# A change to a kernel

A Trainium2 kernel in Tile. Each change is traced through the code before it is run; then its result is given, and at the end why.

## The inputs

From the reference program:

~~~python
D_MODEL = 1024
BATCH = 1
SEQ = 512
DEPTH = 1
HEAD_DIM = 64
RWKV_HEADS = 4
RWKV_N = 64
RWKV_W = RWKV_HEADS * RWKV_N
RWKV_DECAY_RANK = 64
RWKV_AAA_RANK = 64
RWKV_GATE_RANK = 128
RWKV_LN_EPS = 64e-5
MLSTM_HEADS = 4
MLSTM_DV = 64
MLSTM_DK = 32
MLSTM_W = MLSTM_HEADS * MLSTM_DV
MLSTM_CONV = 4
MLSTM_CHUNK = 64
GATE_SOFTCAP = 15.0
SWA_Q_HEADS = 4
SWA_KV_HEADS = 2
SWA_WINDOW = 128
SWA_W = SWA_Q_HEADS * HEAD_DIM
SWA_KV_W = SWA_KV_HEADS * HEAD_DIM
FOX_HEADS = 4
FOX_W = FOX_HEADS * HEAD_DIM
ATTN_BLOCK = 128
REL_BUCKETS = 32
REL_MAX_DIST = 128
D_FF = 2816
FFN_CONV = 3
NORM_EPS = 1e-6
RWKV_SPLITS = (RWKV_W, RWKV_W, RWKV_W, RWKV_DECAY_RANK, RWKV_AAA_RANK, RWKV_GATE_RANK)
MLSTM_SPLITS = (2 * MLSTM_HEADS * MLSTM_DK, MLSTM_W, MLSTM_W, MLSTM_HEADS, MLSTM_HEADS)
SWA_SPLITS = (SWA_W, SWA_KV_W, SWA_KV_W)
FOX_SPLITS = (FOX_W, FOX_W, FOX_W, FOX_HEADS)
GROUP_SPLITS = (sum(RWKV_SPLITS), sum(MLSTM_SPLITS), sum(SWA_SPLITS), sum(FOX_SPLITS))
CHUNK = 64
def setup_inputs(seed=0):
    out = dict(first_inputs(seed))
    for name, value in second_inputs(seed + 1).items():
        if name != "x":
            out[name + "_2"] = value
    return out
def setup_inputs(seed=0):
    import zlib
    import numpy as np
    out = dict(_drawn_inputs(seed))
    spreads = {}
    factors = {'rwkv_w_up': 3.314,
     'rwkv_ln_b': 5.078,
     'mlstm_conv_b': 2.866,
     'mlstm_b_i': 8.0,
     'swa_sinks': 8.0,
     'ffn_conv_b': 4.006,
     'ffn1_norm_2': 8.0,
     'mix_norm_2': 3.45,
     'b_a_2': 61.751,
     'gla_out_norm_2': 64.0,
     'ffn2_norm_2': 31.92,
     'final_norm_2': 7.455}
    for name, (base, spread) in spreads.items():
        noise = np.random.default_rng([zlib.crc32(name.encode()), seed]).standard_normal(out[name].shape)
        drawn = base * np.exp(spread * noise) if base else spread * noise
        out[name] = jnp.asarray(drawn.astype(out[name].dtype))
    for name, factor in factors.items():
        out[name] = (out[name] * factor).astype(out[name].dtype)
    return out
~~~

## The kernel

This version passes the check below. Parts that the changes do not touch are left out, as marked.

~~~python
import math
from contextlib import ExitStack
import numpy as np
import concourse.bass as bass
import concourse.tile as tile
from concourse import mybir
F32 = mybir.dt.float32
F32R = mybir.dt.float32r
AF = mybir.ActivationFunctionType
ALU = mybir.AluOpType
AX = mybir.AxisListType
PSUM = bass.MemoryType.PSUM
P = 128
T = 512
DM = 1024
KD = DM // P
DFF = 2816
MF = DFF // P
EPS = 1e-6
ALL, LEFT, RIGHT = slice(0, T), slice(0, T // 2), slice(T // 2, T)
class Core:
    def __init__(self, tc, ctx, params, consts, bytes_, pcol, ccol, bcol):
        self.tc, self.nc = tc, tc.nc
        nc = tc.nc
        self.pcol, self.ccol, self.bcol = pcol, ccol, bcol
        pool = lambda name, bufs, space=None: ctx.enter_context(
            tc.tile_pool(name=name, bufs=bufs, **({"space": space} if space else {})))
        self.cp = pool("cp", 1)
        self.wst = pool("wst", 3)
        self.whi = pool("whi", 2)
        self.wlo = pool("wlo", 2)
        self.tmp = pool("tmp", 2)
        self.acc = pool("acc", 2, PSUM)
        self.par = self.cp.tile([P, params.shape[1]], F32, tag="par", name="par")
        nc.scalar.dma_start(self.par, params)
        self.con = self.cp.tile([P, consts.shape[1]], F32, tag="con", name="con")
        nc.scalar.dma_start(self.con, consts)
        self.byt = self.cp.tile([P, bytes_.shape[1]], mybir.dt.uint8, tag="byt", name="byt")
        self.x = self.cp.tile([P, KD, T], F32, tag="x", name="x")
        self.hh = self.cp.tile([P, KD, T], F32R, tag="hh", name="hh")
        self.hl = self.cp.tile([P, KD, T], F32R, tag="hl", name="hl")
    def load_bytes(self, bytes_, tp):
        n = bytes_.shape[1]
        for i, tag in enumerate("EH"):
            cols = slice(i * n // 2, (i + 1) * n // 2)
            t = tp.tile([P, n // 2], tag)
            self.nc.gpsimd.dma_start(t, bytes_[:, cols])
            self.nc.scalar.copy(self.byt[:, cols], t)
    def pc(self, name, i=0, n=1):
        o = self.pcol[name] + i
        return self.par[:, o:o + n]
    def cc(self, name):
        o, n = self.ccol[name]
        return self.con[:, o:o + n]
    def bc(self, name):
        o, n = self.bcol[name]
        return self.byt[:, o:o + n]
    def chunk_sums(self, out, x):
        self.nc.vector.tensor_tensor_scan(out, self.bc("reset"), x, 0.0, op0=ALU.mult, op1=ALU.add)
    def psum(self, name="acc"):
        return self.acc.tile([P, T], F32, tag="acc", name=name)
    def split(self, hi, lo, src, eng="act"):
        nc = self.nc
        if eng == "act":
            nc.scalar.copy(hi, src)
        else:
            nc.vector.tensor_copy(hi, src)
        nc.vector.tensor_sub(lo, src, hi.bitcast(F32))
    def stage(self, src):
        n = src.shape[1]
        st = self.wst.tile([P, 1024], F32, tag="st", name="st")[:, :n]
        self.nc.sync.dma_start(st, src)
        return st
    def load_split(self, hi, lo, src):
        self.split(hi, lo, self.stage(src).rearrange("p (a b) -> p a b", b=hi.shape[2]))
    def weights(self, src, hold=None):
        nc = self.nc
        n = src.shape[1]
        st = self.stage(src)
        if hold is None:
            hi = self.whi.tile([P, 1024], F32R, tag="hi", name="hi")[:, :n]
            lo = self.wlo.tile([P, 1024], F32R, tag="lo", name="lo")[:, :n]
            self.split(hi, lo, st)
            return lambda i: (hi[:, i * P:(i + 1) * P], lo[:, i * P:(i + 1) * P])
        for q in range(0, n, 512):
            r = slice(0, min(512, n - q))
            self.split(hold[q // 512][:, r], hold[2 + q // 512][:, r], st[:, q:min(q + 512, n)])
        c = lambda i: slice(i % 4 * P, i % 4 * P + P)
        return lambda i: (hold[i // 4][:, c(i)], hold[2 + i // 4][:, c(i)])
    def mm3(self, ps, w, act, i, start, stop):
        nc = self.nc
        (wh, wl), (ah, al) = w(i), act(i)
        nc.tensor.matmul(ps, wh, ah, start=start, stop=False)
        nc.tensor.matmul(ps, wl, ah, start=False, stop=False)
        nc.tensor.matmul(ps, wh, al, start=False, stop=stop)
    def mm(self, ps, w, act, order, start=True, stop=True):
        for n, i in enumerate(order):
            self.mm3(ps, w, act, i, start and n == 0, stop and n == len(order) - 1)
    def h_act(self, cols=slice(0, T)):
        return lambda i: (self.hh[:, i, cols], self.hl[:, i, cols])
    def rsqrt_cols(self, y, v):
        V, i32 = self.nc.vector, mybir.dt.int32
        t = self.tmp.tile([P, 16], F32, tag="rsq_t", name="rsq_t")[:, :v.shape[1]]
        V.tensor_scalar(t.bitcast(i32), v.bitcast(i32), 1, None, op0=ALU.logical_shift_right)
        V.tensor_scalar(y.bitcast(i32), t.bitcast(i32), -1.0, float(0x5F3759DF),
                        op0=ALU.mult, op1=ALU.add)
        for _ in range(3):
            V.scalar_tensor_tensor(t, y, -0.5, y, op0=ALU.mult, op1=ALU.mult)
            V.tensor_mul(t, t, v)
            V.scalar_tensor_tensor(y, t, 1.5, y, op0=ALU.add, op1=ALU.mult)
    def squares(self, a, src, first, cols=ALL, eng=None):
        nc = self.nc
        if first:
            nc.scalar.activation(a[:, cols], src, AF.Square)
            return
        s = self.tmp.tile([P, T], F32, tag="rms_sq", name="rms_sq")
        nc.scalar.activation(s[:, cols], src, AF.Square)
        (eng or nc.vector).tensor_add(a[:, cols], a[:, cols], s[:, cols])
    def rms(self, r, a, cols=ALL, psum=None):
        nc, psum = self.nc, psum or self.psum
        j0, j1 = cols.start // P, cols.stop // P
        n = j1 - j0
        pc = psum("rms_pc")
        for j in range(j0, j1):
            nc.tensor.matmul(pc[:, j - j0:j - j0 + 1], a[:, j * P:(j + 1) * P],
                             self.cc("ones")[:, 0:1], start=True, stop=True)
        v = self.tmp.tile([P, 4], F32, tag="rms_v", name="rms_v")[:, 0:n]
        nc.vector.tensor_scalar(v, pc[:, 0:n], 1.0 / DM, EPS, op0=ALU.mult, op1=ALU.add)
        rc = self.tmp.tile([P, 4], F32, tag="rms_rc", name="rms_rc")[:, 0:n]
        self.rsqrt_cols(rc, v)
        pb = psum("rms_pb")
        for j in range(n):
            nc.tensor.matmul(pb[:, j * P:(j + 1) * P], rc[:, j:j + 1].to_broadcast([P, P]),
                             self.cc("ident"), start=True, stop=True)
        if r is None:
            return pb[:, 0:n * P]
        nc.scalar.copy(r[:, cols], pb[:, 0:n * P])
    def new_r(self):
        self.r = self.tmp.tile([P, T], F32, tag="rms_r", name="rms_r", bufs=1)
        return self.r
    def new_a(self):
        return self.tmp.tile([P, T], F32, tag="rms_acc", name="rms_acc", bufs=1)
    def head_rsqrt(self, psum, sq, nh, mul, add, low=None, more=None):
        nc = self.nc
        n = len(sq)
        pick = self.cc("hsel") if nh == 2 else self.cc("ones")[:, 0:1]
        pc = psum("hr_pc")
        for j in range(4):
# ... lines 149 to 155 left out
        v = self.tmp.tile([P, 16], F32, tag="hr_v", name="hr_v")[:, :4 * n * nh]
        if low is None:
            nc.vector.tensor_scalar(v, pc[:, :4 * n * nh], mul, add, op0=ALU.mult, op1=ALU.add)
        else:
            nc.vector.tensor_scalar_max(v, pc[:, :4 * n * nh], low)
        rc = self.tmp.tile([P, 16], F32, tag="hr_rc", name="hr_rc")[:, :4 * n * nh]
        self.rsqrt_cols(rc, v)
        w = P // nh
        for i in range(n):
            pb = psum("hr_pb")
            for j in range(4):
                for a in range(nh):
                    o = (j * n + i) * nh + a
                    nc.tensor.matmul(pb[a * w:(a + 1) * w, j * P:(j + 1) * P],
                                     rc[:, o:o + 1].to_broadcast([P, w]),
                                     self.cc("ident"), start=True, stop=True)
            yield pb
    def prenorm_tile(self, gname, m, cols=ALL):
        nc = self.nc
        g = self.pc(gname, m)
        nc.scalar.activation(self.hh[:, m, cols], self.x[:, m, cols], AF.Copy, scale=g)
        nc.vector.scalar_tensor_tensor(self.hl[:, m, cols], self.x[:, m, cols], g,
                                       self.hh[:, m, cols].bitcast(F32),
                                       op0=ALU.mult, op1=ALU.subtract)
    def prenorm_half(self, gname):
        def between(cols):
            for m in range(KD):
                self.prenorm_tile(gname, m, cols)
        return between
    def prenorm(self, gname, psum=None):
        a = self.new_a()
        for m in range(KD):
            self.prenorm_tile(gname, m)
        for m in range(KD):
            self.squares(a, self.x[:, m, :], m == 0)
        self.rms(self.new_r(), a, psum=psum)
    def project(self, w_ap, idx, psum=None):
        w = self.weights(w_ap[idx])
        ps = (psum or self.psum)("proj")
        self.mm(ps, w, self.h_act(), range(KD))
        return ps
class Segment:
    def __init__(self, c, ctx, name):
        self.c = c
        pool = lambda n, **k: ctx.enter_context(c.tc.tile_pool(name=name + n, bufs=1, **k))
        self.sp = pool("s")
        self.pp = ctx.enter_context(c.tc.tile_pool(name=name + "p", bufs=6, space=PSUM))
        self.turn = 0
    def psum(self, name="ps"):
        return self.pp.tile([P, T], F32, tag="ps", name=name)
    def slot(self, tag, dtype=F32):
        return self.sp.tile([P, T], dtype, tag=tag, name=tag)
    def small(self, tag, shape):
        return self.sp.tile(shape, F32, tag=tag, name=tag)
    def scratch(self, n=T):
        self.turn = (self.turn + 1) % 8
        return self.sp.tile([P, T + 2], F32, tag=f"t{self.turn}", name="t")[:, 0:n]
    def hold(self, tags):
        return [self.slot(t, F32R) for t in tags]
    def post(self, m, ps, cols, gname):
        c = self.c
        if m == 0:
            self.yt, self.a = [None] * KD, c.new_a()
        if cols.start == 0:
            self.yt[m] = self.slot(f"{self.ytag}{m}")
        c.nc.scalar.activation(self.yt[m][:, cols], ps[:, cols], AF.Copy, scale=c.pc(gname, m))
        c.squares(self.a, ps[:, cols], m == 0, cols)
    def residual(self, cols, gnext):
        c = self.c
        V = c.nc.vector
        r = c.rms(None, self.a, cols)
        for m in range(KD):
            t, x = self.yt[m][:, cols], c.x[:, m, cols]
            V.tensor_mul(t, t, r)
            V.tensor_add(x, x, t)
            c.prenorm_tile(gnext, m, cols)
    def next_rms(self, cols=ALL):
        c = self.c
        self.a = c.new_a()
        for m in range(KD):
            c.squares(self.a, c.x[:, m, cols], m == 0, cols, c.nc.gpsimd)
        c.rms(c.new_r(), self.a, cols)
    LEAD_HOLD = [[], [], [f"h{q}" for q in range(4)]]
    def lead_weights(self, w_up, idx, holds=LEAD_HOLD):
        return [self.c.weights(w_up[i], self.hold(h) if h else None) for i, h in zip(idx, holds)]
    def lead(self, w_up, idx, ws, more):
        c = self.c
        tiles = [(w, self.psum()) for w in ws]
        for cols in (LEFT, RIGHT):
            for k in range(KD):
                for w, ps in tiles:
                    c.mm3(ps[:, cols], w, c.h_act(cols), k, k == 0, k == KD - 1)
        res = {i: ps for i, (w, ps) in zip(idx, tiles)}
        res.update((i, c.project(w_up, i, self.psum)) for i in more)
        self.next_rms()
        return res
    def out_proj(self, w_out, act, order, holds, emit, between, after, started={}):
        c = self.c
        ws = {}
# ... lines 255 to 267 left out
        for cols in (LEFT, RIGHT):
# ... lines 269 to 273 left out
    def up(self, w_up, gate, ready):
        c = self.c
        V = c.nc.vector
# ... lines 277 to 286 left out
    CHUNKS = ((0, 8), (8, 16), (16, 22))
    def f_act(self, k0, cols):
        return lambda i: (self.fh[k0 + i][:, cols], self.fl[k0 + i][:, cols])
    def down_weights(self, w_down, m, n):
        k0, k1 = self.CHUNKS[n]
        return self.c.weights(w_down[m][:, k0 * P:k1 * P])
    def down_tile(self, w_down, m, ps, cols, ws=()):
        for n, (k0, k1) in enumerate(self.CHUNKS):
            w = ws[n] if n < len(ws) else self.down_weights(w_down, m, n)
            self.c.mm(ps[:, cols], w, self.f_act(k0, cols), range(k1 - k0), n == 0, n == 2)
    def held(self, w_down, m):
        c = self.c
        res = []
        for n in range(2):
            h, l = (t[:, 4 * n:4 * n + 4, RIGHT] for t in (c.hh, c.hl))
            c.load_split(h, l, w_down[m][:, 8 * n * P:8 * (n + 1) * P])
            res.append(lambda i, n=n: tuple(
                t[:, 4 * n + i // 2, T // 2 + i % 2 * P:T // 2 + (i % 2 + 1) * P]
                for t in (c.hh, c.hl)))
        k0, k1 = self.CHUNKS[2]
        res.append(c.weights(w_down[m][:, k0 * P:k1 * P], self.hold([f"h{q}" for q in range(4)])))
        return res
    def down(self, w_down, emit, between, after=lambda: None):
# ... lines 310 to 329 left out
def conv_gate(c, sg):
    nc = c.nc
    def gate(m, ps):
        g = sg.scratch(T + 2)
        nc.gpsimd.memset(g[:, 0:2], 0.0)
        nc.vector.tensor_mul(g[:, 2:T + 2], ps, c.r)
        s = sg.scratch()
        nc.scalar.activation(s, g[:, 0:T], AF.Copy, scale=c.pc("ffn_conv_w", m))
        for j in (1, 2):
            nc.vector.scalar_tensor_tensor(s, g[:, j:T + j], c.pc("ffn_conv_w", j * MF + m), s,
                                           op0=ALU.mult, op1=ALU.add)
        nc.scalar.activation(s, s, AF.Gelu_apprx_tanh, bias=c.pc("ffn_conv_b", m))
        return s
    return gate
def silu_gate(c, sg):
    def gate(m, ps):
        g = sg.scratch()
        c.nc.vector.tensor_mul(g, ps, c.r)
        c.nc.scalar.activation(g, g, AF.Silu)
        return g
    return gate
def add_half(c):
    def emit(m, ps, cols):
        x = c.x[:, m, cols]
        c.nc.vector.scalar_tensor_tensor(x, ps[:, cols], 0.5, x, op0=ALU.mult, op1=ALU.add)
    return emit
class Rwkv:
    def __init__(self, c, ctx, w_in, up, dram):
        self.c, self.w_in, self.up, self.dram = c, w_in, up, dram
        pool = lambda name, bufs, **k: ctx.enter_context(
            c.tc.tile_pool(name=name, bufs=bufs, **k))
        self.t1, self.t2 = pool("rw1", 1), pool("rw2", 2)
        self.psm = pool("rwps", 2, space=PSUM)
        self.psc = pool("rwpc", 1, space=PSUM)
        self.st = None
    def psum(self, name="ps"):
        return self.psm.tile([P, T], F32, tag="ps", name=name)
    def cpsum(self, name):
        return self.psc.tile([P, T], F32, tag="pc", name=name)
    def full(self, tag):
        return self.t1.tile([P, T], F32, tag=tag, name=tag)
    def work(self):
        return self.t2.tile([P, T + 1], F32, tag="w", name="w", bufs=8)
    def prepare(self, load):
        c = self.c
        nc, V, A, PE = c.nc, c.nc.vector, c.nc.scalar, c.nc.tensor
        psum, full = self.psum, self.full
        one_mu = self.t1.tile([P, 8], F32, tag="one_mu", name="one_mu")
        V.tensor_scalar(one_mu, c.pc("rwkv_mu", 0, 8), -1.0, 1.0, op0=ALU.mult, op1=ALU.add)
        one_ka = self.t1.tile([P, 2], F32, tag="one_ka", name="one_ka")
        V.tensor_scalar(one_ka, c.pc("rwkv_k_a", 0, 2), -1.0, 1.0, op0=ALU.mult, op1=ALU.add)
        z = [None] * 8
        for i in (6, 2, 3, 0, 1, 4, 5, 7):
            ps = c.project(self.w_in, i, psum if i in (3, 0) else None)
            zp = self.work()
            nc.gpsimd.memset(zp[:, 0:1], 0.0)
            V.tensor_mul(zp[:, 1:T + 1], ps, c.r)
            z[i] = c.x[:, i, :]
            t = self.work()[:, 0:T]
            A.activation(t, zp[:, 1:T + 1], AF.Copy, scale=one_mu[:, i:i + 1])
            V.scalar_tensor_tensor(z[i], zp[:, 0:T], c.pc("rwkv_mu", i), t,
                                   op0=ALU.mult, op1=ALU.add)
        load()
        A.activation(z[6][0:64, :], z[6][0:64, :], AF.Tanh)
        K0 = math.exp(-0.5)
        ar, sg, aa, kk, eb, sq = [], [], [], [], [], []
        for p in range(2):
            pw = psum("pw")
            PE.matmul(pw, self.up[0:64, p * P:(p + 1) * P], z[6][0:64, :], start=True, stop=True)
            ar.append(self.t1.tile([P, 2, T], F32, tag=f"ar{p}", name=f"ar{p}"))
            sg.append(ar[p][:, 0, :])
            A.activation(sg[p], pw, AF.Sigmoid, bias=c.pc("rwkv_w0", p))
            pa = psum("pa")
            PE.matmul(pa, self.up[64:128, p * P:(p + 1) * P], z[6][64:128, :], start=True, stop=True)
            aa.append(full(f"a{p}"))
            A.activation(aa[p], pa, AF.Sigmoid, bias=c.pc("rwkv_a0", p))
            kk.append(full(f"kk{p}"))
            V.tensor_scalar_mul(kk[p], z[2 + p], c.pc("rwkv_k_k", p))
            sq.append(self.work()[:, 0:T])
            A.activation(sq[p], kk[p], AF.Square)
        A.activation(z[7], z[7], AF.Sigmoid)
        kn = list(c.head_rsqrt(psum, sq, 2, 1.0, 0.0, low=1e-24))
        self.dec = self.t1.tile([P, 2, 8], F32, tag="dec", name="dec")
        for p in range(2):
            cs = self.work()[:, 0:T]
            c.chunk_sums(cs, sg[p])
            eb.append(ar[p][:, 1, :])
            A.activation(eb[p], cs, AF.Exp, scale=-K0)
            V.tensor_copy(self.dec[:, p, :], eb[p].rearrange("p (a b) -> p a b", b=64)[:, :, 63])
            V.tensor_mul(kk[p], kk[p], kn[p])
            V.tensor_sub(sg[p], cs, sg[p])
            A.activation(sg[p], sg[p], AF.Exp, scale=-K0)
            V.scalar_tensor_tensor(sg[p], kk[p], -1.0, sg[p], op0=ALU.mult, op1=ALU.mult)
            A.activation(cs, cs, AF.Exp, scale=K0)
            V.tensor_mul(kk[p], kk[p], aa[p])
            V.tensor_mul(kk[p], kk[p], cs)
            V.tensor_scalar(aa[p], aa[p], c.pc("rwkv_k_a", p), one_ka[:, p:p + 1],
                            op0=ALU.mult, op1=ALU.add)
            V.tensor_mul(aa[p], aa[p], z[2 + p])
            V.tensor_mul(eb[p], eb[p], z[p])
            V.tensor_mul(z[p], z[p], aa[p])
            V.tensor_mul(aa[p], aa[p], cs)
            brk = self.t1.tile([P, P], F32, tag="brk", name="brk")
            V.tensor_scalar_mul(brk, c.cc("bones"), c.pc("rwkv_r_k", p))
            pb = psum("pb")
            PE.matmul(pb, brk, z[p], start=True, stop=True)
            V.tensor_mul(z[p], pb, z[4 + p])
        self.ar, self.al, self.be, self.ka, self.rh, self.z = ar, sg, kk, aa, eb, z
        self.y = [z[6], z[2]]
        self.blocks = {}
        self.invert()
        self.pm = [[self.work()[:, 0:384].rearrange("p (a b) -> p a b", a=3) for _ in range(4)]
                   for _ in range(2)]
        self.xs = [self.t1.tile([P, 256], F32, tag=f"xs{p}", name=f"xs{p}") for p in range(2)]
        for t in self.pm[0] + self.pm[1] + self.xs:
            nc.gpsimd.memset(t, 0.0)
    def invert(self):
        c = self.c
        nc, V, A, PE = c.nc, c.nc.vector, c.nc.scalar, c.nc.tensor
        self.lt = self.t1.tile([P, 4, 2, 2, P], F32, tag="lt", name="lt")
# ... lines 450 to 463 left out
        down = self.dram.tile([8, 16 * 256], F32, tag="inv1", name="inv1")
# ... lines 465 to 480 left out
        self.inv = self.dram.tile([8, 4, 4 * 512], F32, tag="inv2", name="inv2")
        nc.gpsimd.dma_start(self.inv.rearrange("b j (s e) -> (b j s) e", s=4), inv)
    def local(self, j):
        c = self.c
        nc, V, A, PE = c.nc, c.nc.vector, c.nc.scalar, c.nc.tensor
        psum = self.psum
        tj = slice(j * P, (j + 1) * P)
        tile_ = lambda shape, tag, n=2: self.t2.tile(shape, F32, tag=tag, name=tag, bufs=n)
# ... lines 489 to 563 left out
    def chain(self, j):
        c = self.c
        nc, V, A, PE = c.nc, c.nc.vector, c.nc.scalar, c.nc.tensor
        tok, pm, zw = self.blocks.pop(j)
        if self.st is None:
            self.st = self.t2.tile([P, 2, P], F32, tag="st", name="st", bufs=3)
            nc.gpsimd.memset(self.st, 0.0)
        us = [self.t2.tile([P, P], F32, tag=f"u{p}", name=f"u{p}", bufs=1) for p in range(2)]
        before = []
        for ch in range(2):
# ... lines 574 to 581 left out
            sn = self.t2.tile([P, 2, P], F32, tag="st", name="st", bufs=3)
# ... lines 583 to 587 left out
            for p in range(2):
                V.scalar_tensor_tensor(sn[:, p, :], sn[:, p, :],
                                       self.dec[:, p, 2 * j + ch:2 * j + ch + 1], c.cc("bones"),
                                       op0=ALU.mult, op1=ALU.mult)
            self.st = sn
        py = self.cpsum("py")
        for p in range(2):
            for ch in range(2):
                t0 = j * P + 64 * ch
                PE.matmul(py[:, p * P + 64 * ch:p * P + 64 * ch + 64], before[ch][:, p, :],
                          self.rh[p][:, t0:t0 + 64], start=p == 0 and ch == 0, stop=False)
            for q, src in ((0, us[p]), (2, tok[p][:, 3, :])):
                for h in range(2):
                    PE.matmul(py[64 * h:64 * h + 64, p * P:(p + 1) * P], src[:, 64 * h:64 * h + 64],
                              pm[2 * p + h][:, q, :], start=False,
                              stop=p == 1 and q == 2)
        for p in range(2):
            A.copy(self.y[p][:, j * P:(j + 1) * P], py[:, p * P:(p + 1) * P])
    def steps(self):
        for j in range(4):
            yield from self.local(j)
            yield
            if j > 0:
                self.chain(j - 1)
                yield
        self.chain(3)
        yield
        self.finish()
        yield
    def finish(self):
        c = self.c
        nc, V, A, PE = c.nc, c.nc.vector, c.nc.scalar, c.nc.tensor
        sq, y = [], self.y
        for p in range(2):
            pmn = self.psum("pmn")
            PE.matmul(pmn, c.cc("bones"), y[p], start=True, stop=True)
            V.scalar_tensor_tensor(y[p], pmn, -1.0 / 64, y[p], op0=ALU.mult, op1=ALU.add)
            sq.append(self.work()[:, 0:T])
            A.activation(sq[p], y[p], AF.Square)
        for p, rs in enumerate(c.head_rsqrt(self.psum, sq, 2, 1.0 / 64, 64e-5)):
            V.tensor_mul(y[p], y[p], rs)
            V.tensor_scalar(y[p], y[p], c.pc("rwkv_ln_w", p), c.pc("rwkv_ln_b", p),
                            op0=ALU.mult, op1=ALU.add)
            V.tensor_add(y[p], y[p], self.z[p])
            pg = self.psum("pg")
            PE.matmul(pg, c.gup[:, p * P:(p + 1) * P], self.z[7], start=True, stop=True)
            V.tensor_mul(y[p], y[p], pg)
class Mixers:
    def __init__(self, c, ctx, w_in, spare):
        self.c, self.w_in = c, w_in
        pool = lambda name, bufs, **k: ctx.enter_context(
            c.tc.tile_pool(name=name, bufs=bufs, **k))
        self.mp = pool("mx", 1)
        self.psm = pool("mxps", 3, space=PSUM)
        self.b = spare
        self.half = self.mp.tile([P, 256], mybir.dt.bfloat16, tag="half", name="half")
        for i, n in enumerate(("ident", "above")):
            c.nc.gpsimd.tensor_copy(self.half[:, i * P:(i + 1) * P], c.cc(n))
        self.yb = [self.tile([P, T], f"yb{p}") for p in range(2)]
        self.yc = [self.tile([P, T], f"yc{p}") for p in range(2)]
    def psum(self, name="ps"):
        return self.psm.tile([P, T], F32, tag="ps", name=name)
    def tile(self, shape, tag, bufs=1):
        return self.mp.tile(shape, F32, tag=tag, name=tag, bufs=bufs)
    def scratch(self):
        return self.tile([P, T + 3], "g", 2)[:, 0:T]
    def values(self, n):
        c = self.c
        ps = c.project(self.w_in, n)
        t = self.scratch()
        c.nc.vector.tensor_mul(t, ps, c.r)
        pt = self.psum("pt")
        for j in range(4):
            c.nc.tensor.transpose(pt[:, j * P:(j + 1) * P], t[:, j * P:(j + 1) * P], c.cc("ident"))
        return pt.rearrange("p (a b) -> p a b", a=4)
    def gates(self):
        c = self.c
        V, A, PE = c.nc.vector, c.nc.scalar, c.nc.tensor
        ps = c.project(self.w_in, 19)
        u, th, b = self.scratch(), self.scratch(), self.b
        V.tensor_mul(u, ps, c.r)
        V.tensor_scalar(u, u, c.pc("gate_b"), None, op0=ALU.add)
        A.activation(th, u, AF.Tanh, scale=1.0 / 15.0)
        V.tensor_scalar(th, th, c.cc("is_cap"), 15.0, op0=ALU.mult, op1=ALU.mult)
        V.scalar_tensor_tensor(u, u, c.cc("not_cap"), th, op0=ALU.mult, op1=ALU.add)
        A.activation(th, u, AF.Abs)
        A.activation(th, th, AF.Exp, scale=-1.0)
        A.activation(th, th, AF.Ln, bias=1.0)
        V.scalar_tensor_tensor(th, u, 0.0, th, op0=ALU.min, op1=ALU.subtract)
        V.tensor_tensor_scan(b, c.cc("ones")[:, 0:1].to_broadcast([P, T]), th, 0.0,
                             op0=ALU.mult, op1=ALU.add)
        R = 97
        pe = self.psum("pe")[0:R, :]
        PE.matmul(pe, c.cc("ident")[:, 2:2 + R], u, start=True, stop=True)
        pb = self.psum("pb")[0:R, :]
        PE.matmul(pb, c.cc("ident")[:, 1:1 + R], b, start=True, stop=True)
        e, self.guard, self.top = th[0:R, :], self.tile([P, T], "A"), self.tile([P, T], "B")
        guard = self.guard[0:R, :]
        A.copy(guard, pb)
        V.tensor_sub(e, pe, guard)
        V.tensor_tensor_scan(self.top[0:R, :], e, e, 0.0, op0=ALU.max, op1=ALU.max)
        V.tensor_add(guard, guard, self.top[0:R, :])
        A.activation(guard, guard, AF.Exp, scale=-1.0)
        pc = self.psum("pc")
# ... lines 692 to 694 left out
        self.e = self.tile([P, 16], "e")
        V.tensor_copy(self.e, pc[:, 0:16])
    def mlstm_inputs(self):
        c = self.c
        nc, V, A = c.nc, c.nc.vector, c.nc.scalar
        self.qk = []
        for n in range(2):
            ps = c.project(self.w_in, 8 + n)
            zp = self.tile([P, T + 3], "g", 2)
            nc.gpsimd.memset(zp[:, 0:3], 0.0)
            V.tensor_mul(zp[:, 3:T + 3], ps, c.r)
            t = self.tile([P, T], "CD"[n])
# ... lines 707 to 712 left out
        self.mv = self.tile([P, 4, 2, 192], "E")
# ... lines 714 to 718 left out
        self.den = self.tile([P, T], "F")
        nc.gpsimd.memset(self.den, 0.0)
    def mlstm_head(self, h):
        c = self.c
        V, A, PE = c.nc.vector, c.nc.scalar, c.nc.tensor
# ... lines 724 to 729 left out
        dg = self.tile([P, 4, P], "G")
        V.tensor_add(dg, four(pm), c.cc("below").unsqueeze(1).to_broadcast([P, 4, P]))
        ex = self.tile([P, 1280], "H")
# ... lines 733 to 756 left out
    def mlstm_finish(self):
        c = self.c
        V, A = c.nc.vector, c.nc.scalar
# ... lines 760 to 773 left out
    def window_bias(self, scr, rel, hot):
        nc = self.c.nc
        rl = self.tile([33, 4], "rl")
        nc.gpsimd.memset(rl, 1.0)
        nc.gpsimd.dma_start(rl[0:32, :], rel)
        ht = self.tile([P, T], "F")[0:33, 0:383]
        nc.gpsimd.dma_start(ht, hot)
        ps = self.psum()
        nc.tensor.matmul(ps[0:4, 0:383], rl, ht, start=True, stop=True)
        row = self.tile([P, T], "A")[0:4, 0:383]
# ... lines 784 to 787 left out
    def window_inputs(self, scr):
        c = self.c
        V, A = c.nc.vector, c.nc.scalar
        self.bias = self.tile([P, 4, 256], "swb")
# ... lines 792 to 795 left out
        for n, f in ((12, 0.125), (13, 0.125), (14, 1.0)):
            ps = c.project(self.w_in, n)
            self.sq.append(self.tile([P, T], f"sw{n}"))
            V.scalar_tensor_tensor(self.sq[-1], ps, f, c.r, op0=ALU.mult, op1=ALU.mult)
        self.sv = self.tile([P, T], "C").rearrange("p (a b) -> p a b", a=4)
        A.copy(self.sv, self.values(24))
    def window_block(self, j):
        c = self.c
        V, A, PE = c.nc.vector, c.nc.scalar, c.nc.tensor
        k0 = P if j == 0 else 0
        tj = slice(j * P, (j + 1) * P)
        sv = self.tile([P, 1280], "H")[:, 0:1024].rearrange("p (a b c) -> p a b c", a=2, b=2)
        for kv in range(2):
# ... lines 809 to 814 left out
            V.tensor_add(s[:, :, k0:256], ps.rearrange("p (a b) -> p a b", a=2)[:, :, k0:256],
                         self.bias[:, 2 * kv:2 * kv + 2, k0:256])
            sink = c.pc("sinks", 2 * kv, 2)
            mx, es, sm = (self.tile([P, 2], t, 2) for t in ("smx", "ses", "ssm"))
            V.tensor_reduce(mx, s[:, :, k0:256], axis=AX.X, op=ALU.max)
            V.tensor_max(mx, mx, sink)
            V.tensor_sub(es, sink, mx)
            V.tensor_scalar_mul(mx, mx, -1.0)
            for g in range(2):
                A.activation(s[:, g, k0:256], s[:, g, k0:256], AF.Exp, bias=mx[:, g:g + 1],
                             accum_out=sm[:, g:g + 1])
            A.activation(es, es, AF.Exp)
# ... lines 827 to 829 left out
            for g in range(2):
                V.tensor_scalar_mul(s[:, g, k0:256], s[:, g, k0:256], sm[:, g:g + 1])
                for b in range(k0 // P, 2):
                    PE.transpose(pt[:, g, b * P:(b + 1) * P], s[:, g, b * P:(b + 1) * P],
                                 c.cc("ident"))
            A.copy(s[:, :, k0:256], pt[:, :, k0:256])
            po = self.psum("po")
            for b in range(k0 // P, 2):
                for g in range(2):
                    PE.matmul(po[64 * g:64 * g + 64, 0:P], self.sv[:, j - 1 + b, r],
                              s[:, g, b * P:(b + 1) * P], start=b == k0 // P, stop=b == 1)
            A.copy(self.yc[kv][:, tj], po[:, 0:P])
    def fox_inputs(self, p):
        c = self.c
        nc, V, A = c.nc, c.nc.vector, c.nc.scalar
        self.fqk = []
        for w in range(2):
            ps = c.project(self.w_in, 15 + 2 * w + p)
            for g in range(2):
                row = self.b[32 * (2 * p + g):32 * (2 * p + g) + 1, :]
                t = self.tile([P, T], "ABCD"[2 * w + g])
                nc.gpsimd.memset(t[64:128, :], 0.0)
                V.scalar_tensor_tensor(t[0:64, :], ps[64 * g:64 * g + 64, :], 1.0 if w else 0.125,
                                       c.r[64 * g:64 * g + 64, :], op0=ALU.mult, op1=ALU.mult)
                if w == 0:
                    A.copy(t[64:65, :], row)
                    nc.gpsimd.memset(t[96:97, :], 1.0)
                else:
                    nc.gpsimd.memset(t[64:65, :], 1.0)
                    A.activation(t[96:97, :], row, AF.Copy, scale=-1.0)
                self.fqk.append(t)
        self.fv = self.tile([P, 1536], "E")[:, 0:T].rearrange("p (a b) -> p a b", a=4)
        A.copy(self.fv, self.values(22 + p))
    def fox_block(self, p, j, out):
        c = self.c
        V, A, PE = c.nc.vector, c.nc.scalar, c.nc.tensor
        n = (j + 1) * P
        wt = []
        for g in range(2):
            ps = self.psum("ps")
            PE.matmul(ps[:, 0:n], self.fqk[g][:, j * P:n], self.fqk[2 + g][:, 0:n],
                      start=True, stop=False)
            PE.matmul(ps[:, j * P:n], self.half[:, 0:P], self.half[:, P:2 * P], start=False, stop=True)
            mx, sm = (self.tile([P, 1], t, 4) for t in ("fmx", "fsm"))
            V.tensor_reduce(mx, ps[:, 0:n], axis=AX.X, op=ALU.max, negate=True)
            s = self.tile([P, T], "FG"[g])
            A.activation(s[:, 0:n], ps[:, 0:n], AF.Exp, bias=mx, accum_out=sm)
            V.reciprocal(sm, sm)
            V.tensor_scalar_mul(s[:, 0:n], s[:, 0:n], sm)
            pt = self.psum("pt")
            for b in range(j + 1):
                PE.transpose(pt[:, b * P:(b + 1) * P], s[:, b * P:(b + 1) * P], c.cc("ident"))
            A.copy(s[:, 0:n], pt[:, 0:n])
            wt.append(s)
        po = self.psum("po")
        for b in range(j + 1):
            for g in range(2):
                PE.matmul(po[64 * g:64 * g + 64, 0:P], self.fv[:, b, 64 * g:64 * g + 64],
                          wt[g][:, b * P:(b + 1) * P], start=b == 0, stop=b == j)
        A.copy(out[:, j * P:n], po[:, 0:P])
    def steps(self, scr, rel, hot, out):
        self.window_bias(scr, rel, hot)
        yield
        self.gates()
        yield
        self.mlstm_inputs()
        yield
        for h in range(4):
            self.mlstm_head(h)
            yield
        self.window_inputs(scr)
        yield
        self.mlstm_finish()
        yield
        for j in range(4):
            self.window_block(j)
            yield
        for p in range(2):
            self.fox_inputs(p)
            out.append(self.tile([P, T], f"sw{12 + p}"))
            yield
            for j in range(4):
                self.fox_block(p, j, out[p])
                yield
MERGE = "MMMMMMMMMMMMMRRRRRRRMMRRMMMRRRRRRMMMRRRRRMMR"
def mixer1(c, x_in, w_in, w_out, up, rel, hot, bytes_):
    nc, tc = c.nc, c.tc
    put = lambda i, t: c.split(c.hh[:, i, :], c.hl[:, i, :], t)
    with ExitStack() as ctx:
        dram = ctx.enter_context(tc.tile_pool(name="dram", bufs=1, space=bass.MemoryType.DRAM))
        scr = dram.tile([4, P * 383], F32, tag="scr", name="scr")
        rw = Rwkv(c, ctx, w_in, up, dram)
        mx = Mixers(c, ctx, w_in, c.x[:, 3, :])
        c.prenorm("norm_mix_pre", mx.psum)
        out = []
        streams = {"R": rw.steps(), "M": mx.steps(scr, rel, hot, out)}
        rw.prepare(lambda: c.load_bytes(bytes_, mx))
        for s in MERGE:
            next(streams[s], None)
        for i, t in enumerate(mx.yb + mx.yc + out):
            put(2 + i, t)
        started = {}
        for m in range(2):
            w, ps = c.weights(w_out[m]), c.psum()
            c.mm(ps, w, c.h_act(), range(2, KD), stop=False)
            started[m] = w, ps
        for p in range(2):
            put(p, rw.y[p])
        nc.gpsimd.dma_start(c.x, x_in)
    return started
def mixer2(c, sg, w_in, ready, w_out, wa2_in, after):
    nc = c.nc
    V, A, PE = nc.vector, nc.scalar, nc.tensor
    psum, slot = sg.psum, sg.slot
    four = lambda t: t.rearrange("p (a b) -> p a b", a=4)
    proj = lambda i, own=False: ready[i] if i in ready else c.project(w_in, i, psum if own else None)
    wa2 = slot("h2")[0:16, 0:256]
    nc.gpsimd.dma_start(wa2, wa2_in)
# ... lines 948 to 950 left out
    for p in range(2):
        pa = psum("pa")
        PE.matmul(pa, wa2[:, p * P:(p + 1) * P], al, start=True, stop=True)
        t = sg.scratch()
        A.activation(t, pa, AF.Abs, bias=c.pc("b_a_2", p))
        A.activation(t, t, AF.Exp, scale=-1.0)
        A.activation(t, t, AF.Ln, bias=1.0)
        m = sg.scratch()
        V.tensor_scalar(m, pa, c.pc("b_a_2", p), 0.0, op0=ALU.add, op1=ALU.min)
        V.tensor_sub(t, m, t)
        b.append(slot(f"fh{8 + p}"))
        c.chunk_sums(b[p], t)
    qk = []
    for n in range(4):
        qk.append(slot(f"fh{10 + n}"))
        V.scalar_tensor_tensor(qk[n], proj(n, True), 0.125 if n < 2 else 1.0, c.r,
                               op0=ALU.mult, op1=ALU.mult)
    q, k = qk[:2], qk[2:]
# ... lines 969 to 1011 left out
                    V.tensor_mul(dst, four(ps), c.cc("ident").unsqueeze(1).to_broadcast([P, 4, P]))
# ... lines 1013 to 1026 left out
        A.activation(e, e, AF.Exp, scale=1.0 / 16)
        V.tensor_mul(k[p], k[p], e)
        e = sg.scratch()
        A.activation(e, b[p], AF.Exp, scale=1.0 / 16)
# ... lines 1031 to 1075 left out
        ps = proj(21 + m)
# ... lines 1077 to 1085 left out
        ps = proj(17 + m)
# ... lines 1087 to 1095 left out
    def emit(m, ps, cols):
        V.tensor_add(c.x[:, m, cols], c.x[:, m, cols], ps[:, cols])
# ... lines 1098 to 1105 left out
    def emit(cols):
        for m in range(KD):
            c.squares(a, c.x[:, m, cols], m == 0, cols)
        c.rms(r, a, cols)
        for m in range(KD):
            t = sg.scratch()[:, cols]
            nc.vector.scalar_tensor_tensor(t, c.x[:, m, cols], c.pc("final_norm_2", m), r[:, cols],
                                           op0=ALU.mult, op1=ALU.mult)
            nc.sync.dma_start(out[:, m, cols], t)
    return emit
def pack_w(w):
    k, m = w.shape
    return np.ascontiguousarray(
        w.reshape(k // P, P, m // P, P).transpose(2, 1, 0, 3).reshape(m // P, P, k))
def build_consts():
    def table():
        cols, parts = {}, []
        def add(name, a):
            b = np.zeros((P, a.shape[1]), a.dtype)
            b[:a.shape[0]] = a
            cols[name] = (sum(q.shape[1] for q in parts), a.shape[1])
            parts.append(b)
        return cols, parts, add
# ... lines 1129 to 1132 left out
    fcol, fparts, add = table()
    add("ident", f32(np.eye(P)))
    add("ones", f32(np.ones((P, P))))
    add("bones", f32(blk(64)))
    add("above", f32(np.where(lower.T, -1e30, 0.0)))
    add("below", f32(np.where(lower, 1e30, 0.0)))
    add("hsel", f32((i[:, None] // 64) == np.arange(2)[None, :]))
# ... lines 1140 to 1145 left out
    bcol, bparts, add = table()
# ... lines 1147 to 1157 left out
    bucket = np.where(dc < 16, dc, np.minimum(big, 31))
    hot = np.zeros((33, 383), np.float32)
    hot[bucket[ok], np.arange(383)[ok]] = 1.0
    hot[32, ~ok] = -1e30
    return (fcol, np.concatenate(fparts, 1)), (bcol, np.concatenate(bparts, 1)), hot
def pack_params(vecs):
    cols, parts, o = {}, [], 0
    for name, v in vecs:
        v = np.asarray(v).reshape(-1)
        n = -(-v.size // P)
        b = np.zeros((n * P,), np.float32)
        b[:v.size] = v
        cols[name] = o
        parts.append(b.reshape(n, P).T)
        o += n
    return cols, np.ascontiguousarray(np.concatenate(parts, 1))
def build_program(tc, x_in, w_in, w_out, w_up, w_down, f1_up, f1_down, w_in2, w_out2, f2_up, f2_down,
                  wa_up, g_up, wa2, rel, params, consts, bytes_, hot, out, cols):
    nc = tc.nc
    with ExitStack() as ctx:
        c = Core(tc, ctx, params, consts, bytes_, *cols)
        small = {}
        for name, src in (("wa_up", wa_up), ("g_up", g_up)):
            small[name] = c.cp.tile([src.shape[0], 256], F32, tag=name, name=name)
            nc.gpsimd.dma_start(small[name], src)
        c.gup = small["g_up"]
        for m in range(KD):
            nc.sync.dma_start(c.x[:, m, :], x_in[:, m, :])
        started = mixer1(c, x_in, w_in, w_out, small["wa_up"], rel, hot, bytes_)
        sg = Segment(c, ctx, "d")
        first = [0, MF, 1]
        slots = lambda *a: [[f"f{t}{i + q}" for q in range(4)] for t, i in a]
        sg.ytag = "fh"
        ws = sg.out_proj(w_out, c.h_act, [2, 3, 4, 5, 6, 7, 0, 1], slots(("l", 0), ("l", 4), ("l", 8)),
                         lambda m, ps, cols: sg.post(m, ps, cols, "norm_mix_post"),
                         lambda cols: sg.residual(cols, "norm_ffn_pre"),
                         lambda: sg.lead_weights(w_up, first, slots(("h", 8), ("h", 12), ("h", 16))),
                         started)
        sg.up(w_up, conv_gate(c, sg), sg.lead(w_up, first, ws, [MF + 1]))
        sg.ytag = "t"
        ws = sg.down(w_down, lambda m, ps, cols: sg.post(m, ps, cols, "norm_ffn_post"),
                     lambda cols: sg.residual(cols, "ffn1_norm_2"),
                     lambda: sg.lead_weights(f1_up, first))
        sg.up(f1_up, silu_gate(c, sg), sg.lead(f1_up, first, ws, [MF + 1]))
        ws = sg.down(f1_down, add_half(c), c.prenorm_half("mix_norm_2"),
                     lambda: sg.lead_weights(w_in2, [4, 0, 1]))
        ws = mixer2(c, sg, w_in2, sg.lead(w_in2, [4, 0, 1], ws, [2, 3]), w_out2, wa2,
                    lambda: sg.lead_weights(f2_up, first, slots(("h", 12), ("h", 16), ("l", 18))))
        sg.up(f2_up, silu_gate(c, sg), sg.lead(f2_up, first, ws, [MF + 1]))
        sg.down(f2_down, add_half(c), final_norm(c, sg, out))
def columns1():
    m, w, f = 1024, 1800, 2312
    span = lambda a, n: list(range(a, a + n))
    cols = span(0, 1024) + span(m, 256) + span(m + 512, 256)
    for h in (0, 2, 1, 3):
        cols += span(w + 64 * h, 64)
    cols += span(w + 256, 128) + span(f, 512)
    gates = [-1] * P
    for h in range(4):
        gates[32 * h:32 * h + 3] = [f + 768 + h, m + 772 + h, m + 768 + h]
    return cols + gates + span(m + 256, 256) + span(f + 512, 256) + span(w + 384, 128)
def columns2():
    span = lambda a, n: list(range(a, a + n))
    return span(0, 512) + span(1536, 16) + [-1] * 112 + span(512, 1024) + span(1552, 1536)
def take_cols(w, cols):
    r = np.zeros((w.shape[0], len(cols)), w.dtype)
    c = np.array(cols)
    r[:, c >= 0] = w[:, c[c >= 0]]
    return r
# ... lines 1227 to 1238 left out
    (ccol, consts), (bcol, bytes_), hot = build_consts()
# ... lines 1240 to 1251 left out
def kernel(**inputs):
    import concourse.bacc as bacc
    from concourse import bass_utils
    arrays, cols = pack({n: np.asarray(v) for n, v in inputs.items()})
    nc = bacc.Bacc("TRN2", target_bir_lowering=False, num_devices=1)
    feed = {f"in_{i}_dram": v for i, v in enumerate(arrays)}
    args = [nc.dram_tensor(n, v.shape, mybir.dt.from_np(v.dtype), kind="ExternalInput").ap()
            for n, v in feed.items()]
    out = nc.dram_tensor("out_0_dram", (P, KD, T), F32, kind="ExternalOutput").ap()
# ... lines 1261 to 1266 left out
~~~

## The check

Each version is built for the chip and then run in the instruction-level simulator with its race detector on. The run must end, and the outputs must be finite and agree with the reference within bounds. A version can fail by a data race, a semaphore race, a deadlock, NaN or inf, wrong values, a read of memory that it has not written, or a refusal by the build. The simulator fills memory that was never written with NaN and refuses most reads of bytes that still belong to an earlier tile. Tile gives a tile its slot at its first write; tiles of one tag take their slots in the order in which the code first writes them, while other ready work may be reordered; a deadlock over slots is found when the kernel is built.

## Change 1, to the kernel above

~~~diff
--- before.py
+++ after.py
@@ -34,7 +34,6 @@
         self.par = self.cp.tile([P, params.shape[1]], F32, tag="par", name="par")
         nc.scalar.dma_start(self.par, params)
         self.con = self.cp.tile([P, consts.shape[1]], F32, tag="con", name="con")
-        nc.scalar.dma_start(self.con, consts)
         self.byt = self.cp.tile([P, bytes_.shape[1]], mybir.dt.uint8, tag="byt", name="byt")
         self.x = self.cp.tile([P, KD, T], F32, tag="x", name="x")
         self.hh = self.cp.tile([P, KD, T], F32R, tag="hh", name="hh")
@@ -44,7 +43,7 @@
         for i, tag in enumerate("EH"):
             cols = slice(i * n // 2, (i + 1) * n // 2)
             t = tp.tile([P, n // 2], tag)
-            self.nc.gpsimd.dma_start(t, bytes_[:, cols])
+            self.nc.sync.dma_start(t, bytes_[:, cols])
             self.nc.scalar.copy(self.byt[:, cols], t)
     def pc(self, name, i=0, n=1):
         o = self.pcol[name] + i
@@ -182,12 +181,10 @@
             for m in range(KD):
                 self.prenorm_tile(gname, m, cols)
         return between
-    def prenorm(self, gname, psum=None):
+    def all_squares(self, psum=None):
         a = self.new_a()
         for m in range(KD):
-            self.prenorm_tile(gname, m)
-        for m in range(KD):
-            self.squares(a, self.x[:, m, :], m == 0)
+            self.squares(a, self.x[:, m, :], m == 0, eng=self.nc.gpsimd)
         self.rms(self.new_r(), a, psum=psum)
     def project(self, w_ap, idx, psum=None):
         w = self.weights(w_ap[idx])
@@ -354,8 +351,8 @@
         c.nc.vector.scalar_tensor_tensor(x, ps[:, cols], 0.5, x, op0=ALU.mult, op1=ALU.add)
     return emit
 class Rwkv:
-    def __init__(self, c, ctx, w_in, up, dram):
-        self.c, self.w_in, self.up, self.dram = c, w_in, up, dram
+    def __init__(self, c, ctx, w_in, dram):
+        self.c, self.w_in, self.dram = c, w_in, dram
         pool = lambda name, bufs, **k: ctx.enter_context(
             c.tc.tile_pool(name=name, bufs=bufs, **k))
         self.t1, self.t2 = pool("rw1", 1), pool("rw2", 2)
@@ -370,7 +367,8 @@
         return self.t1.tile([P, T], F32, tag=tag, name=tag)
     def work(self):
         return self.t2.tile([P, T + 1], F32, tag="w", name="w", bufs=8)
-    def prepare(self, load):
+    FIRST = (6, 2)
+    def prepare(self, ready, wa_up, g_up, load):
         c = self.c
         nc, V, A, PE = c.nc, c.nc.vector, c.nc.scalar, c.nc.tensor
         psum, full = self.psum, self.full
@@ -380,7 +378,7 @@
         V.tensor_scalar(one_ka, c.pc("rwkv_k_a", 0, 2), -1.0, 1.0, op0=ALU.mult, op1=ALU.add)
         z = [None] * 8
         for i in (6, 2, 3, 0, 1, 4, 5, 7):
-            ps = c.project(self.w_in, i, psum if i in (3, 0) else None)
+            ps = ready[i] if i in ready else c.project(self.w_in, i, psum if i in (3, 0) else None)
             zp = self.work()
             nc.gpsimd.memset(zp[:, 0:1], 0.0)
             V.tensor_mul(zp[:, 1:T + 1], ps, c.r)
@@ -390,6 +388,10 @@
             V.scalar_tensor_tensor(z[i], zp[:, 0:T], c.pc("rwkv_mu", i), t,
                                    op0=ALU.mult, op1=ALU.add)
         load()
+        self.up = self.t1.tile([P, 256], F32, tag="up", name="up")
+        nc.sync.dma_start(self.up, wa_up)
+        self.gup = self.t1.tile([P, 256], F32, tag="gup", name="gup")
+        nc.sync.dma_start(self.gup, g_up)
         A.activation(z[6][0:64, :], z[6][0:64, :], AF.Tanh)
         K0 = math.exp(-0.5)
         ar, sg, aa, kk, eb, sq = [], [], [], [], [], []
@@ -404,7 +406,7 @@
             aa.append(full(f"a{p}"))
             A.activation(aa[p], pa, AF.Sigmoid, bias=c.pc("rwkv_a0", p))
             kk.append(full(f"kk{p}"))
-            V.tensor_scalar_mul(kk[p], z[2 + p], c.pc("rwkv_k_k", p))
+            A.activation(kk[p], z[2 + p], AF.Copy, scale=c.pc("rwkv_k_k", p))
             sq.append(self.work()[:, 0:T])
             A.activation(sq[p], kk[p], AF.Square)
         A.activation(z[7], z[7], AF.Sigmoid)
@@ -423,14 +425,14 @@
             A.activation(cs, cs, AF.Exp, scale=K0)
             V.tensor_mul(kk[p], kk[p], aa[p])
             V.tensor_mul(kk[p], kk[p], cs)
-            V.tensor_scalar(aa[p], aa[p], c.pc("rwkv_k_a", p), one_ka[:, p:p + 1],
-                            op0=ALU.mult, op1=ALU.add)
+            A.activation(aa[p], aa[p], AF.Identity, scale=c.pc("rwkv_k_a", p),
+                         bias=one_ka[:, p:p + 1])
             V.tensor_mul(aa[p], aa[p], z[2 + p])
             V.tensor_mul(eb[p], eb[p], z[p])
-            V.tensor_mul(z[p], z[p], aa[p])
+            nc.gpsimd.tensor_mul(z[p], z[p], aa[p])
             V.tensor_mul(aa[p], aa[p], cs)
             brk = self.t1.tile([P, P], F32, tag="brk", name="brk")
-            V.tensor_scalar_mul(brk, c.cc("bones"), c.pc("rwkv_r_k", p))
+            A.activation(brk, c.cc("bones"), AF.Copy, scale=c.pc("rwkv_r_k", p))
             pb = psum("pb")
             PE.matmul(pb, brk, z[p], start=True, stop=True)
             V.tensor_mul(z[p], pb, z[4 + p])
@@ -630,7 +632,7 @@
                             op0=ALU.mult, op1=ALU.add)
             V.tensor_add(y[p], y[p], self.z[p])
             pg = self.psum("pg")
-            PE.matmul(pg, c.gup[:, p * P:(p + 1) * P], self.z[7], start=True, stop=True)
+            PE.matmul(pg, self.gup[:, p * P:(p + 1) * P], self.z[7], start=True, stop=True)
             V.tensor_mul(y[p], y[p], pg)
 class Mixers:
     def __init__(self, c, ctx, w_in, spare):
@@ -912,18 +914,29 @@
                 self.fox_block(p, j, out[p])
                 yield
 MERGE = "MMMMMMMMMMMMMRRRRRRRMMRRMMMRRRRRRMMMRRRRRMMR"
-def mixer1(c, x_in, w_in, w_out, up, rel, hot, bytes_):
+def mixer1(c, x_in, w_in, w_out, wa_up, g_up, consts, rel, hot, bytes_):
     nc, tc = c.nc, c.tc
     put = lambda i, t: c.split(c.hh[:, i, :], c.hl[:, i, :], t)
     with ExitStack() as ctx:
         dram = ctx.enter_context(tc.tile_pool(name="dram", bufs=1, space=bass.MemoryType.DRAM))
         scr = dram.tile([4, P * 383], F32, tag="scr", name="scr")
-        rw = Rwkv(c, ctx, w_in, up, dram)
+        rw = Rwkv(c, ctx, w_in, dram)
         mx = Mixers(c, ctx, w_in, c.x[:, 3, :])
-        c.prenorm("norm_mix_pre", mx.psum)
         out = []
         streams = {"R": rw.steps(), "M": mx.steps(scr, rel, hot, out)}
-        rw.prepare(lambda: c.load_bytes(bytes_, mx))
+        ws = []
+        for m in range(KD):
+            if m in (1, 4):
+                ws.append(c.weights(w_in[Rwkv.FIRST[len(ws)]]))
+            nc.sync.dma_start(c.x[:, m, :], x_in[:, m, :])
+        nc.scalar.dma_start(c.con, consts)
+        ps = [c.psum() for _ in ws]
+        for m in range(KD):
+            c.prenorm_tile("norm_mix_pre", m)
+            for i, w in enumerate(ws):
+                c.mm3(ps[i], w, c.h_act(), m, m == 0, m == KD - 1)
+        c.all_squares(mx.psum)
+        rw.prepare(dict(zip(Rwkv.FIRST, ps)), wa_up, g_up, lambda: c.load_bytes(bytes_, mx))
         for s in MERGE:
             next(streams[s], None)
         for i, t in enumerate(mx.yb + mx.yc + out):
@@ -1176,14 +1189,7 @@
     nc = tc.nc
     with ExitStack() as ctx:
         c = Core(tc, ctx, params, consts, bytes_, *cols)
-        small = {}
-        for name, src in (("wa_up", wa_up), ("g_up", g_up)):
-            small[name] = c.cp.tile([src.shape[0], 256], F32, tag=name, name=name)
-            nc.gpsimd.dma_start(small[name], src)
-        c.gup = small["g_up"]
-        for m in range(KD):
-            nc.sync.dma_start(c.x[:, m, :], x_in[:, m, :])
-        started = mixer1(c, x_in, w_in, w_out, small["wa_up"], rel, hot, bytes_)
+        started = mixer1(c, x_in, w_in, w_out, wa_up, g_up, consts, rel, hot, bytes_)
         sg = Segment(c, ctx, "d")
         first = [0, MF, 1]
         slots = lambda *a: [[f"f{t}{i + q}" for q in range(4)] for t, i in a]
~~~

### Trace

1. The diff, in order.
 - `Core.__init__`: the DMA that fills `con` is removed; the tile in pool `cp` stays.
 - `load_bytes`: the staging DMA moves from gpsimd to sync.
 - `prenorm` becomes `all_squares`: no `prenorm_tile` calls, and the adds go to gpsimd.
 - `Rwkv.__init__`: the `up` argument is dropped.
 - `prepare`: takes `ready`, `wa_up`, `g_up`; uses ready PSUM tiles for i = 6 and 2; allocates `up` and `gup` in `rw1` with two sync DMAs.
 - `prepare`: three VectorE scalings become ScalarE activations, and one multiply goes to gpsimd.
 - `finish`: `c.gup` becomes `self.gup`.
 - `mixer1`: new arguments; builds `rw` and `mx`, then loads weights, `x` and `con`, then prenorms with two projections interleaved, then squares, then `prepare`.
 - `build_program`: the small tiles and the `x` loads are removed.

2. Who writes `con` before each read? `self.con = self.cp.tile(...)` remains in `Core.__init__` without a writer. The only writer in the new text is `nc.scalar.dma_start(c.con, consts)` in `mixer1`, after the loop that loads `x`. The code between must be listed.
 - `Core(...)`: writes `par`, does not touch `con`.
 - `build_program` then calls `mixer1` directly.
 - `Rwkv(c, ctx, w_in, dram)`: creates pools only and sets `self.st = None`; no `cc` call.
 - `Mixers(c, ctx, w_in, c.x[:, 3, :])`: allocates `half` [128, 256] bf16 and runs `for i, n in enumerate(("ident", "above")): c.nc.gpsimd.tensor_copy(self.half[:, i * P:(i + 1) * P], c.cc(n))`.
 `cc` returns `self.con[:, o:o + n]`. These two copies therefore come before the DMA in program order. Trip i = 0 reads the 128 columns of `ident`, trip i = 1 the 128 columns of `above`.

3. Could Tile move the DMA ahead of the copies? Dependencies come from the access history in trace order. When the copies are traced, `con` has no write, so there is no read-after-write edge. When the DMA is traced later, it finds two readers of the same bytes and must follow them as a write after read. Reordering of ready work cannot cross that edge. The copies run first on every schedule and read bytes that nobody has written.

4. Does an earlier write cover these bytes under another tile? `cp` has one buffer per tag, and `con` is its tag's only tile. The removed DMA was its sole earlier writer. So the source is fresh memory, which the simulator holds as NaN. The read stays in bounds, and float32 to bfloat16 on GpSimd from SBUF is an operation the previous version performs on loaded data. The fault is only the missing content.

5. Is the result used? `fox_block` does `PE.matmul(ps[:, j * P:n], self.half[:, 0:P], self.half[:, P:2 * P], start=False, stop=True)`, with both halves as operands. Nothing printed rewrites `half`. The scores and then `out` depend on `half`, so the read is no dead access.

6. `load_bytes` on sync. The tile is made by `Mixers.tile`, hence F32, and `self.byt` is uint8 through a ScalarE copy. The Trainium skill says (DMA: Bandwidth & Descriptors) that a cast during DMA is SWDGE only. If the DRAM array were uint8, the sync DMA would be illegal. Its dtype is set in the left-out lines of `build_consts` or `pack`. A staging tile of F32 followed by a cast makes sense for an F32 source, since a uint8 source could go straight to `byt`. This place stays open but is unlikely to be a fault.

7. Ready PSUM tiles. `ps = [c.psum() for _ in ws]` takes both slots of `acc` (bufs 2). For m = 0 both groups start, `m == 0` giving start on the first `mm3`; m = 3 accumulates; m = 7 stops. They are different tiles and therefore different banks, so one start does not clear the other's bits. `all_squares(mx.psum)` draws `rms_pc` and `rms_pb` from `mxps` (3 slots), not from `acc`. In `prepare`, i = 6 and i = 2 are consumed first, i = 3 and i = 0 use `psum`, and i = 1 takes an `acc` slot after `V.tensor_mul` has read 6. No slot cycle appears.

8. Weights. `ws` gets column tile 6 at m = 1 and 2 at m = 4, matching `FIRST = (6, 2)`. `whi` and `wlo` have 2 slots each and both are held until m = 7; the next `weights` call is for i = 3 in `prepare`, traced after the matmuls. `wst` has 3 slots and each stage is released after its split. This closes.

9. The `x` order. `x[:, 6, :]` is overwritten as `z[6]` in `prepare`, after `all_squares` and all prenorm tiles were traced. Tile adds the write-after-read edges. `c.r` is set by `new_r()` inside `all_squares` before `prepare` reads it.

10. `up` and `gup`. Both are written by whole-tile DMAs before `PE.matmul(pw, self.up[0:64, ...])` and before `finish`. The reads of partitions 64:128 of `up` agree with a 128-row source, and `RWKV_GATE_RANK = 128` gives `g_up` 128 rows. The bytes move from `cp` to `rw1`, 1 KiB each per partition, so space in this phase does not grow.

11. New operands. `A.activation(..., AF.Identity, scale=..., bias=one_ka[:, p:p + 1])` computes scale times input plus bias, the old formula. The `AF.Copy` forms carry a per-partition scale, as `prenorm_tile` does. `nc.gpsimd.tensor_mul(z[p], z[p], aa[p])` has SBUF operands only; the multiply with `pb` stays on VectorE. The gpsimd adds in `squares` touch `rms_acc` and `rms_sq`, both in SBUF. No PSUM access by GpSimd arises.

12. Weighing. The read of `con` in `Mixers.__init__` happens on every schedule, near the start, before the constants DMA that must follow it. The dtype question of step 6 would be a build refusal, but no printed line shows it. The forecast is a read of never-written memory, by the gpsimd copies of `ident` and `above` into `half`.

Verdict before the run: it reads memory that it has not written, or goes out of bounds (chance of passing: 4 in 100).

### Result

The version read memory that it had not written, or went out of bounds.

~~~text
RuntimeError: Attempt to read data for sbuf tensor con_75 (id: 7) accessed memory that's uninitialized
~~~

## Trying a fix

Steps 2 to 4 found this fault: `con_75` (id: 7) in the message is the `con` tile, which the copies into `half` read unwritten. A repair must trace those copies after the DMA. Building `Mixers` later does so and keeps the constants behind the `x` loads.

~~~diff
--- before.py
+++ after.py
@@ -922,7 +922,4 @@
         scr = dram.tile([4, P * 383], F32, tag="scr", name="scr")
         rw = Rwkv(c, ctx, w_in, dram)
-        mx = Mixers(c, ctx, w_in, c.x[:, 3, :])
-        out = []
-        streams = {"R": rw.steps(), "M": mx.steps(scr, rel, hot, out)}
         ws = []
         for m in range(KD):
@@ -931,4 +928,7 @@
             nc.sync.dma_start(c.x[:, m, :], x_in[:, m, :])
         nc.scalar.dma_start(c.con, consts)
+        mx = Mixers(c, ctx, w_in, c.x[:, 3, :])
+        out = []
+        streams = {"R": rw.steps(), "M": mx.steps(scr, rel, hot, out)}
         ps = [c.psum() for _ in ws]
         for m in range(KD):
~~~

The copies now follow the whole-tile write of `con`, and nothing traced earlier calls `cc`. `mx` still exists before `all_squares(mx.psum)`. Pools keep their order and sizes; PSUM needs 2 + 2 + 1 + 3 = 8 banks as before. The remaining risk is a hidden fault, chiefly the dtype of `bytes_` on the sync queue, which rests on left-out lines; an F32 source is likely, so a pass is expected. Chance of passing: 88 in 100.

The patched version passed the check.

The run confirms that the read is cured, and no further fault showed in the simulator; the patched version was not run on a chip. Building `Mixers` after the DMA supplies the true dependency and nothing beyond it, and no part of the change is given up. "Behind the `x` loads" holds for the order of the code: the two loads go out on different queues with no dependency between them. No other printed place needs mending. The forecast's F32 source for `bytes_` was a guess at left-out lines, and the pass shows that the sync DMA is accepted.

## Why change 1 failed

The rule is Tile's tracking of accesses in the order of the code: a read waits only for writes already traced, and the simulator then refuses most reads of bytes that nobody wrote, these copies' among them. Before the change, the DMA in `Core.__init__` was traced ahead of these copies and protected them. A chip would be harmed too: by the code, `half` takes whatever SBUF holds and feeds the mask matmul in `fox_block`; not run.

The trace in hindsight. Steps 2 and 3 decided it. Step 11 holds: the `AF.Copy` forms carry a per-partition scale, and the gpsimd adds in `squares` touch only `rms_acc` and `rms_sq`, both in SBUF. Step 6's doubt, the dtype of `bytes_` on a sync DMA, rested on left-out lines and a guess. The patched version keeps that DMA unchanged, so the build accepts it. Step 10 took the 128 rows of `wa_up` from its use. Steps 7 and 8 on slots are borne out by that pass, as far as the build and simulator go.

To carry over. When a load is moved later in the code, list every read of that tile between the old place and the new, including reads inside constructors, because Tile orders a read only behind writes already traced.
